# A change to a kernel

A Trainium2 kernel in raw Bass. Each change is traced through the code before it is run; then its result is given, and at the end why.

## The inputs

From the reference program:

~~~python
D_MODEL = 2048
BATCH = 1
SEQ = 128
DEPTH = 1
DEC_BATCH = 1
DEC_SEQ = 512
PAST_LEN = 128
GRID_W = 64
D_RNN = 1024
RNN_BLOCKS = 8
RNN_BS = D_RNN // RNN_BLOCKS
CONV_W = 4
CONV_LEFT = 2
LRU_C = 8.0
N_HEADS = 8
HD = 64
VD = 2 * HD
QK_W = N_HEADS * 2 * HD
ATT_W = N_HEADS * VD
Q_BLOCK = 128
ROPE_BASE = 10000.0
ROPE_AXIS_DIM = HD // 2
N_EXPERTS = 16
D_EXPERT = 1024
EC_FACTOR = 2
EPS = 1e-6
IN_COLS = 2 * D_RNN + 2 * QK_W + ATT_W + 2 * D_MODEL
SPLITS = (D_RNN, 2 * D_RNN, 2 * D_RNN + QK_W, 2 * D_RNN + 2 * QK_W, 2 * D_RNN + 2 * QK_W + ATT_W)
kernel_name = 'hybrid_diffusion_rglru_diffattn_ec'
~~~

The reference program's inputs, by name, type and shape:

~~~text
x_prompt: float32 [1, 128, 2048]
x_sample: float32 [1, 512, 2048]
cache_k: float32 [1, 1, 128, 8, 128]
cache_v: float32 [1, 1, 128, 8, 128]
state_rnn: float32 [1, 1, 2, 1024]
c: float32 [1, 2048]
c_ctx: float32 [2048]
w_mod: float32 [1, 2048, 12288]
b_mod: float32 [1, 12288]
g_pre1: float32 [1, 2048]
g_post1: float32 [1, 2048]
g_pre2: float32 [1, 2048]
g_post2: float32 [1, 2048]
w_in: float32 [1, 2048, 9216]
conv_w: float32 [1, 4, 1024]
conv_b: float32 [1, 1024]
lru_wr: float32 [1, 2, 8, 128, 128]
lru_br: float32 [1, 2, 1024]
lru_wi: float32 [1, 2, 8, 128, 128]
lru_bi: float32 [1, 2, 1024]
lru_lam: float32 [1, 2, 1024]
lam_q1: float32 [1, 64]
lam_k1: float32 [1, 64]
lam_q2: float32 [1, 64]
lam_k2: float32 [1, 64]
g_sub: float32 [1, 128]
w_a_out: float32 [1, 1024, 2048]
w_b_out: float32 [1, 1024, 2048]
w_o: float32 [1, 2048, 2048]
w_router: float32 [1, 2048, 16]
w_e_gate: float32 [1, 16, 2048, 1024]
w_e_up: float32 [1, 16, 2048, 1024]
w_e_down: float32 [1, 16, 1024, 2048]
~~~

## The kernel

This version passes the check below. Parts that the changes do not touch are left out, as marked.

~~~python
from contextlib import ExitStack
import numpy as np
import concourse.bass as bass
from concourse import mybir
F32 = mybir.dt.float32
F32R = mybir.dt.float32r
U32 = mybir.dt.uint32
ALU = mybir.AluOpType
ACT = mybir.ActivationFunctionType
AX = mybir.AxisListType
P = 128
D = 2048
N_LAT, N_CTX = 512, 128
N_TOK = N_LAT + N_CTX
TT = N_TOK // P
HALF = N_TOK // 2
KT = D // P
# ... lines 18 to 23 left out
D_EXP = 1024
# ... lines 25 to 31 left out
NRAW = 4
NHL = 2
INC = 32
NEH = 3
NSLOT = 8
UNITS = 24
QUADS = [8, 2, 8, 8, 4, 8, NE * 6]
# ... lines 39 to 49 stand in the diff
    row, col = (pos // GRID_W).astype(np.float32), (pos % GRID_W).astype(np.float32)
    axis = HD // 2
    inv = (np.float32(10000.0) ** (-np.arange(0, axis, 2, dtype=np.float32) / np.float32(axis))).astype(np.float32)
    ang = np.concatenate([row[:, None] * inv, col[:, None] * inv], axis=-1).astype(np.float32)
# ... lines 54 to 56 left out
class Own:
    def __init__(self, eng, sem):
        self.eng, self.sem, self.n, self.off = eng, sem, 0, 0
    def done(self, ins):
        ins.then_inc(self.sem, 1)
        self.n += 1
    def settle(self):
        self.eng.wait_ge(self.sem, self.n + self.off)
    def enter(self, it, per):
        self.start, self.per, self.off = self.n, per, it * per
    def leave(self, count):
        assert self.n - self.start == self.per, (self.n - self.start, self.per)
        self.n, self.off = self.start + count * self.per, 0
def trunk(nc, a, out_ctx, out_lat, out_k, out_v, out_state):
    ctx = ExitStack()
    with ctx:
        base = -(-nc.sbuf_base // 64) * 64
        top = {"at": base}
        def at(name, shape, dt, offset):
            size = int(np.prod(shape[1:])) * 4
            assert offset % 32 == 0 and offset + size <= nc.sbuf_usable_end, (name, offset, size)
            return nc.alloc_sbuf_tensor_at(name, shape, dt, offset=offset)
# ... lines 79 to 82 left out
        def sem(name):
            return ctx.enter_context(nc.semaphore(name))
        def dram(name, shape):
            return nc.dram_tensor(name, shape, F32).ap()
        UB = D * 4
        raw_at = area(NRAW * UB)
        raw = at("raw", [P, NRAW, D], F32, raw_at)
        split_at = area(NHL * UB)
        w_hi = at("w_hi", [P, NHL, D], F32R, split_at)
        w_lo = at("w_lo", [P, NHL, D], F32R, area(NHL * UB))
# ... lines 93 to 99 left out
        misc = at("misc", [P, 32], F32, area(128))
        stats = at("stats", [P, 64], F32, area(256))
        state_col = at("state_col", [P, 2 * NB], F32, area(64))
        eps_col, lam_col, gsub_col, ones_col = (misc[:, i:i + 1] for i in range(4))
        s0 = top["at"]
        s_end = nc.sbuf_usable_end
        PLACED = {}
        def place(at0, items):
            o, made = at0, {}
            for name, shape, dt in items:
                made[name] = at(name, shape, dt, o)
                PLACED[name] = o
                o += -(-int(np.prod(shape[1:])) * 4 // 64) * 64
            assert o <= s_end, (o, s_end)
            return made
        zT = at("zT", [P, KT, N_TOK], F32, rb)
# ... lines 116 to 137 stand in the diff
                       ("q_in", [P, N_TOK], F32),
                       ("q", [P, N_TOK], F32), ("k", [P, N_TOK], F32),
                       ("k_all", [P, PAST + N_TOK], F32),
                       ("k_past", [P, P], F32), ("k_new", [P, P], F32), ("v", [P, TT + 1, P], F32),
# ... lines 142 to 148 left out
        reg1 = PLACED["probs"]
        L = place(reg1, [(n, [P, N_TOK], F32) for n in
                         ("lr0", "la0", "ld0", "lr1", "la1", "li0", "li1", "ld1")])
        mix = at("mix", [P, KT, N_TOK], F32, s0)
        lg = misc[:, 8:24]
        G = place(s0 + KT * N_TOK * 4, [("gate", [P, 2, 2, N_TOK], F32), ("mix_b", [P, N_TOK], F32)])
        t_out = at("t_out", [P, TT, D], F32, s0)
        late = s0 + TT * UB + 6016
# ... lines 157 to 195 left out
        assert raw2_at + 3 * UB <= rb + KT * N_TOK * 4
# ... lines 197 to 200 left out
        assert PLACED["idx_e"] + 64 <= late, PLACED["idx_e"] - s0 - TT * UB
        state_rows = at("state_rows", [2 * NB, P], F32, rb + UB)
        ps = ctx.enter_context(nc.psum_tensor("ps", [P, 8, 512], F32))
# ... lines 204 to 209 left out
        d_f = dram("d_f", [N_TOK, D])
        raw_loaded = [sem(f"raw_loaded{i}") for i in range(2 * NRAW)]
        mod_loaded = [sem(f"mod_loaded{i}") for i in range(NMOD)]
        hi_ready = sem("hi_ready")
        lo_ready = sem("lo_ready")
        halves_used = sem("halves_used")
        phase = sem("phase")
        pool_own, dve_own, act_own = sem("pool_own"), sem("dve_own"), sem("act_own")
        par_loaded, x_lat_loaded, x_ctx_loaded = sem("par_loaded"), sem("x_lat_loaded"), sem("x_ctx_loaded")
        S = {n: sem(n) for n in (
            "const_set", "c_loaded", "rows_turned", "cols_ready", "c_act", "c_ready", "small_dve", "small_act",
            "lam_val", "lam_spread",
            "sqrt_x", "xn_ready", "x_turned", "xt_act", "xt_dve", "b_loaded", "m_row_ready", "m_stored",
            "zero_stored", "row_act", "mod_used", "mod_hi", "mod_lo", "mod_summed", "rows3_turned", "a1_ready", "tok_hi", "tok_lo",
            "bank_done", "bank_taken", "v_stored", "in_a_done", "in_taken", "in_stored",
            "rope_loaded", "xr_loaded", "lruw_loaded", "gr_loaded", "q_loaded", "k_loaded", "kp_loaded",
# ... lines 226 to 237 left out
            "aff_ready", "affT_done",
            "affT_taken", "top_ready", "topT_done", "wr_loaded",
            "idx_ready", "gathered", "xsT_done", "xs_hi_done", "xs_lo_done", "silu_done", "up_half", "hid_done", "hidT_done",
# ... lines 241 to 247 stand in the diff
                 "y_done": ("x2_ready", TT)}
        for name, (early, _) in LATER.items():
            S[name] = S[early]
        CREDIT = {"mod_used": KT, "m_row_ready": 1, "bank_taken": TT, "v_free": 1, "in_taken": 2, "stage_free": 2,
# ... lines 252 to 256 left out
        def wait(eng, name, value):
            eng.wait_ge(S[name], value + (LATER[name][1] if name in LATER else CREDIT.get(name, 0)))
        def used(n):
            return 2 * n + 2 * NHL
        def half_of(p):
            return slice(p * 1024, (p + 1) * 1024)
        def split_hi(act, quad, j, fine=False):
            quad, j = quad + j // NRAW, j % NRAW
            u = quad * NRAW + j
            act.wait_ge(raw_loaded[j], (quad + 1) * INC)
            for p in range(2 if fine else 1):
                act.wait_ge(halves_used, 2 * u + (p + 1 if fine else 2))
                s = half_of(p) if fine else slice(0, D)
                act.activation(w_hi[:, j % NHL, s], raw[:, j, s], ACT.Copy).then_inc(hi_ready, 1 if fine else 2)
        def split_lo(dve, quad, j, fine=False):
            quad, j = quad + j // NRAW, j % NRAW
            u = quad * NRAW + j
            for p in range(2 if fine else 1):
                dve.wait_ge(hi_ready, 2 * u + (p + 1 if fine else 2))
                s = half_of(p) if fine else slice(0, D)
                dve.tensor_tensor(w_lo[:, j % NHL, s], raw[:, j, s], w_hi[:, j % NHL, s].bitcast(F32),
                                  ALU.subtract).then_inc(lo_ready, 1 if fine else 2)
        def raw_slot(k):
            j = k % NSLOT
            return raw[:, j, :] if j < NRAW else (raw2[:, 1, :], raw2[:, 2, :], raw3[:], raw2[:, 0, :])[j - NRAW]
        def exp_loads(e, k):
            return (Q_EXP * INC if k % NSLOT < NRAW else 0) + (UNITS // NSLOT * e + k // NSLOT + 1) * 16
        def exp_unit(e, k):
            return Q_EXP * NRAW + e * UNITS + k
        def exp_split_hi(act, e, k):
            first = isinstance(e, int) and e == 0 and k < NEH
            act.wait_ge(raw_loaded[k % NSLOT], exp_loads(e, k))
            act.wait_ge(halves_used, used(Q_EXP * NRAW) if first else 2 * exp_unit(e, k))
            act.activation(we_hi[:, k % NEH, :], raw_slot(k), ACT.Copy).then_inc(hi_ready, 2)
        def exp_split_lo(dve, e, k):
            dve.wait_ge(hi_ready, 2 * exp_unit(e, k) + 2)
            TTn = dve.tensor_tensor
            TTn(we_lo[:, k % NEH, :], raw_slot(k), we_hi[:, k % NEH, :].bitcast(F32), ALU.subtract
# ... lines 295 to 308 stand in the diff
            else:
                eng.sem_inc(phase, 1)
            eng.wait_ge(phase, 4 * k)
        def o_banks(ps_, c):
            return (3 * (c % 2), 3) if ps_ == 0 else (2 * (c % 2), 2)
        def o_bank_wait(eng, ps_, c, i):
# ... lines 315 to 317 left out
            else:
                eng.wait_ge(halves_used, used((Q_O + 4 * ps_ + c + 1) * 4))
# ... lines 320 to 331 left out
        def _(sp):
            def load(quad, j, parts):
                sp.wait_ge(lo_ready, 2 * (quad * NRAW + j + 1))
                for dst, src in parts:
                    sp.dma_start(dst, src).then_inc(raw_loaded[j], INC // 2)
# ... lines 337 to 355 left out
            def mod_tiles(g, n):
                for k in range(MOD_FROM[n], MOD_FROM[n] + MOD_TILES[n]):
                    if k >= NMOD:
                        wait(sp, "mod_used", g * KT + k + 1 - NMOD)
# ... lines 360 to 363 left out
                    sp.dma_start(mod_raw[:, k % NMOD, :], w_mod[k * P:(k + 1) * P, (g + 2) * D:(g + 3) * D]
                                 ).then_inc(mod_loaded[k % NMOD], 16)
# ... lines 366 to 379 left out
            sp.wait_ge(halves_used, used(Q_AB * 4))
# ... lines 381 to 415 left out
            def expert(e):
                for k in range(UNITS):
                    u, first = exp_unit(e, k), isinstance(e, int) and k < NSLOT
                    if not first:
                        sp.wait_ge(lo_ready, 2 * u - 6)
                    elif k < NRAW:
                        sp.wait_ge(lo_ready, 2 * u + 2)
                    elif k == 4:
                        sp.wait_ge(halves_used, used(Q_EXP * 4))
# ... lines 425 to 428 left out
                    if k < KT:
                        src = (wg, wu)[k // 8][bass.ds(e * D + k % 8 * 2 * P, 2 * P), :].rearrange(
                            "(p j) f -> p (j f)", j=2)
                    else:
                        src = wd[bass.ds(e * D_EXP + (k - KT) * P, P), :]
                    sp.dma_start(raw_slot(k), src).then_inc(raw_loaded[k % NSLOT], 16)
# ... lines 435 to 437 left out
            for v in range(2):
                sp.wait_ge(lo_ready, 2 * NRAW + 2 * (exp_unit(NE - 1, KT + v) + 1))
                sp.dma_start(G2[:, v, :], row(d_vec[4 + v:5 + v, :])).then_inc(S["g2_loaded"], 16)
        @block.gpsimd
        def _(pool):
            give(pool, "v_free", "stage_free", "g_stage_free", "k_new_free", "o_n_free", "ye_free")
            def plain():
                pool.sem_inc(S["passed"], 1)
# ... lines 446 to 448 left out
            def flat(x):
                return x.rearrange("(r p) -> r p", p=P)
            def heads(x):
                return x.rearrange("t h e -> t (h e)")
            r2 = A["rows2"]
            loads = [(r2[0:32, :], a["conv_w"][0].rearrange("t (b p) -> (t b) p", p=P)),
                     (r2[32:40, :], flat(a["conv_b"][0])),
                     (r2[40:56, :], a["lru_br"][0].rearrange("d (b p) -> (d b) p", p=P)),
                     (r2[56:72, :], a["lru_bi"][0].rearrange("d (b p) -> (d b) p", p=P)),
# ... lines 458 to 463 stand in the diff
                pool.dma_start(dst, src).then_inc(par_loaded, 16)
# ... lines 465 to 475 stand in the diff
                               ).then_inc(S["v_stored"], 16)
                stored("v_stored", c * 32 + 32, "v_free")
            for u in range(32):
# ... lines 479 to 481 left out
                if u % 8 == 7:
                    g = u // 8
                    pool.wait_ge(S["mod_summed"], g + 1)
                    pool.dma_start(m_row2[:], a["b_mod"][0:1, (g + 2) * D:(g + 3) * D].to_broadcast([2, D])
                                   ).then_inc(S["b_loaded"], 16)
                    wait(pool, "m_row_ready", g + 3)
                    pool.dma_start(d_mod[:, (g + 2) * D:(g + 3) * D], m_row2[:]).then_inc(S["m_stored"], 16)
            pool.wait_ge(S["zero_stored"], TT * 16)
            change(pool, 2, False)
            def load_head(h):
# ... lines 492 to 495 left out
                turns = (("k", "k_turn", 24, "k_loaded"), ("q_in", "q_turn", 16, "q_loaded"))
# ... lines 497 to 544 left out
            for i, (g, gain) in enumerate(((4, "g_pre2"), (2, "g_post1"), (5, "g_post2"))):
                for v in range(2):
                    sl = slice(32 * i + 16 * v, 32 * i + 16 * v + 16)
                    pool.dma_start(vec_rows[sl, :], flat(d_mod[v, g * D:(g + 1) * D])).then_inc(S["vrow_loaded"], 16)
                    pool.dma_start(gain_rows[sl, :], flat(a[gain][0])).then_inc(S["vrow_loaded"], 16)
# ... lines 550 to 565 left out
            def x_tile(q):
                t = ORDER[q]
                src = a["x_sample"][0][t * P:(t + 1) * P, :] if t < TT - 1 else a["x_prompt"][0]
                pool.dma_start(x_t[:, q % 2, :], src).then_inc(S[f"xt_loaded{q % 2}"], 16)
            def bcast(x):
                return x.to_broadcast([P, D])
            pool.wait_ge(halves_used, used((Q_O + 4) * 4))
# ... lines 573 to 589 left out
            def gather(e):
                pool.wait_ge(S["idx_ready"], e + 1)
                plain()
# ... lines 593 to 595 left out
            def scatter(e):
                wait(pool, "ye_ready", 2 * e + 2)
                plain()
                pool.indirect_dma_start(d_f, bass.IndirectOffsetOnAxis(T["sidx"][0:CAP, 0:1], 0), E["ye"][0:CAP, :],
                                        None, compute_op=ALU.add).then_inc(S["scattered"], 16)
                stored("scattered", (e + 1) * 16, "ye_free")
            gather(0)
            with pool.Fori(0, NE - 1) as e:
                gather(e + 1)
                scatter(e)
            scatter(NE - 1)
            change(pool, 5, False)
        @block.scalar
        def _(act):
# ... lines 610 to 630 stand in the diff
                act.activation(stats[:, 8 + t:9 + t], stats[:, t:t + 1], ACT.Sqrt, bias=eps_col, scale=1.0 / D
                               ).then_inc(S["sqrt_x"], 1)
            def take_x(t):
                for kq in (0, 2):
                    act.wait_ge(S["x_turned"], 4 * t + kq + 1)
                    act.activation(xT[:, 4 * kq:4 * kq + 4, t * P:(t + 1) * P],
                                   ps[:, 4 + kq, :].rearrange("p (k n) -> p k n", k=4), ACT.Copy
                                   ).then_inc(S["xt_act"], 1)
            def tokens(k):
                for v, s in ((0, slice(0, N_LAT)), (1, slice(N_LAT, N_TOK))):
                    own.done(act.activation(xT[:, k, s], xT[:, k, s], ACT.Identity, scale=A["A1"][:, v, k:k + 1],
# ... lines 642 to 668 stand in the diff
                for k in range(4 * kq, 4 * kq + 4):
                    if k % 8 == 0:
                        act.wait_ge(S["a1_ready"], k // 8 + 1)
                    tokens(k)
                split_hi(act, Q_V, kq + 1)
            act.wait_ge(S["small_dve"], 1)
            act.activation(A["lams"][0:1, 2:4], A["lams"][0:1, 0:2], ACT.Exp).then_inc(S["small_act"], 1)
            act.wait_ge(S["small_dve"], 2)
            act.activation(A["sp_b"][:], A["sp_a"][:], ACT.Exp, scale=-1.0).then_inc(S["small_act"], 1)
            for kq in range(4):
                split_hi(act, Q_V + 1, kq + 1)
            for u in range(32):
                split_hi(act, Q_IN + u // 4, u % 4 + 1)
                act.wait_ge(S["in_a_done"], u + 1)
                wait(act, "stage_free", u - 1)
                act.activation(stage[:, u % 2, 0:HALF], ps[:, 5, 0:HALF], ACT.Copy).then_inc(S["in_taken"], 1)
                act.wait_ge(halves_used, used(u + Q_IN * 4 + 1))
                act.activation(stage[:, u % 2, HALF:N_TOK], ps[:, 6, 0:HALF], ACT.Copy).then_inc(S["in_taken"], 1)
                if u % 8 == 6:
                    wait(act, "mod_used", (u // 8 + 1) * KT)
                    act.activation(acc_hi[:], mod_acc[:], ACT.Copy).then_inc(S["mod_hi"], 1)
            change(act, 2)
            att = C["att"]
            with act.Fori(0, NH) as h:
                def take(j, half):
# ... lines 694 to 696 left out
                    else:
                        act.wait_ge(halves_used, used(h * 4 + Q_GATE * 4 + j + 1))
                    act.activation(C["g_stage"][:, j % 2, half * HALF:(half + 1) * HALF], ps[:, 5 + half, 0:HALF],
                                   ACT.Copy).then_inc(S["gate_taken"], 1)
# ... lines 701 to 715 left out
                def exps(qt):
# ... lines 717 to 721 left out
                    for c in range(2):
                        if qt < TT - 1:
                            dst, src = halves(C["probs"][:, qt % 2, c, :]), ps[:, 2 * c:2 * c + 2, 0:HALF]
                        else:
                            dst, src = C["probs"][:, qt % 2, c, 0:P], ps[:, 2 * c, 0:P]
# ... lines 727 to 729 left out
                def take_T(qt):
# ... lines 731 to 738 left out
                    else:
                        act.activation(C["pT_ctx"][:], ps[:, 4, 0:P], ACT.Copy).then_inc(S["pdT_taken"], 1)
# ... lines 741 to 779 left out
            def branch(k):
# ... lines 781 to 784 left out
                act.activation(hi[:, k, :], zT[:, k, :], ACT.Copy).then_inc(S["split_in_hi"], 1)
# ... lines 786 to 796 left out
            for x, cols in ((hiA, slice(NB_, N_TOK)), (hiB, slice(0, NB_))):
                for k in range(KT):
                    act.activation(x[:, k, :], mix[:, k, cols], ACT.Copy).then_inc(S["split_in_hi"], 1)
# ... lines 800 to 815 left out
            def square(q):
                t = ORDER[q]
                act.wait_ge(S["x2_ready"], q + 1)
                if q >= 2:
                    act.wait_ge(S[f"h2_stored{q % 2}"], q // 2 * 16)
                own.done(act.activation(h2[:, q % 2, :], t_out[:, t, :], ACT.Square, accum_out=stats[:, 48 + t:49 + t]))
                own.settle()
                act.activation(stats[:, 48 + t:49 + t], stats[:, 48 + t:49 + t], ACT.Sqrt, bias=eps_col, scale=1.0 / D
                               ).then_inc(S["x2_sqrt"], 1)
            def take_x2(q, banks):
                dst = x2T[q // 4]
# ... lines 827 to 870 left out
            def take_xs(e, par):
                b = 4 * par
                act.wait_ge(S["xsT_done"], 2 * e + 1)
                act.activation(xs_hi[:, 0:12, :].rearrange("p (b k) n -> p b (k n)", b=2), ps[:, b + 1:b + 3, 0:6 * CAP],
                               ACT.Copy).then_inc(S["xs_hi_done"], 1)
                act.wait_ge(S["xsT_done"], 2 * e + 2)
                act.activation(xs_hi[:, 12:16, :].rearrange("p k n -> p (k n)"), ps[:, b + 3, 0:4 * CAP],
                               ACT.Copy).then_inc(S["xs_hi_done"], 1)
            def expert(e, par, last):
                a_, b_ = 4 * par, 4 - 4 * par
                for k in range(NEH, UNITS + (0 if last else NEH)):
# ... lines 882 to 885 left out
                    if k == 10:
                        act.wait_ge(halves_used, used(exp_unit(e, 8)))
                        act.activation(E["hid"][0:CAP, :].rearrange("p (b n) -> p b n", b=2), ps[0:CAP, a_:a_ + 2, :],
                                       ACT.Silu).then_inc(S["silu_done"], 1)
                    if k == 17:
                        for h in range(2):
                            act.wait_ge(S["hidT_done"], 2 * e + h + 1)
                            act.activation(hid_hi[:, 4 * h:4 * h + 4, :].rearrange("p k n -> p (k n)"),
                                           ps[:, (a_, b_)[h], 0:4 * CAP], ACT.Copy).then_inc(S["hidT_hi"], 1)
                    if k == 19 and not last:
                        take_xs(e + 1, 1 - par)
                act.wait_ge(halves_used, used(exp_unit(e, UNITS)))
# ... lines 898 to 907 left out
            for t in range(TT):
                act.dma_start(Z["f"][:, t, :], d_f[t * P:(t + 1) * P, :]).then_inc(S[f"f_loaded{min(t, 2)}"], 16)
# ... lines 910 to 917 left out
            for t in range(TT):
                wait(act, "y_done", t + 1)
                dst = out_lat[0, t * P:(t + 1) * P, :] if t < TT - 1 else out_ctx[0]
                act.dma_start(dst, Z["f"][:, t, :]).then_inc(S["y_out"], 16)
            wait(act, "state_row", 1)
            act.dma_start(out_state[0, 0].rearrange("d (b p) -> (d b) p", p=P), state_rows[:]
                          ).then_inc(S["state_stored"], 16)
            act.wait_ge(S["y_out"], TT * 16)
            wait(act, "state_stored", 16)
        @block.vector
        def _(dve):
            give(dve, "m_row_ready", "bank_taken", "o_ready", "mix_done", "ye_ready")
            dve.sem_inc(lo_ready, 2 * NRAW)
            own = Own(dve, dve_own)
            TS, TTn, STT = dve.tensor_scalar, dve.tensor_tensor, dve.scalar_tensor_tensor
            dve.memset(eps_col, EPS)
            dve.memset(mean_mat[:], 1.0 / P)
            dve.memset(A["ones_row"][:], 1.0).then_inc(S["const_set"], 1)
            own.done(dve.memset(A["ones2"][:], 0.0))
            own.settle()
            own.done(dve.memset(A["ones2"][:, 0:4:3], 1.0))
# ... lines 939 to 949 stand in the diff
                own.settle()
                TS(A["diag"][:, t % 2, :], ident[:], stats[:, 16 + t:17 + t], None, ALU.mult).then_inc(S["xn_ready"], 1)
            def take_x(t):
                for kq in (1, 3):
                    dve.wait_ge(S["x_turned"], 4 * t + kq + 1)
                    dve.tensor_copy(xT[:, 4 * kq:4 * kq + 4, t * P:(t + 1) * P],
                                    ps[:, 4 + kq, :].rearrange("p (k n) -> p k n", k=4)).then_inc(S["xt_dve"], 1)
            def mod_columns(g, h):
                dve.wait_ge(S["rows3_turned"], 2 * g + h + 1)
# ... lines 959 to 992 stand in the diff
            dve.sem_inc(S["mod_used"], CREDIT["mod_used"])
            leave(dve)
            def take_values(c):
                wait(dve, "v_free", c)
                for t in range(TT):
                    if t < TT - 1:
                        dve.wait_ge(S["bank_done"], c * (TT - 1) + t + 1)
                    else:
                        dve.wait_ge(halves_used, used((Q_V + c + 1) * 4))
                    dve.tensor_copy(v_stage[:, t, :], ps[:, t, :]).then_inc(S["bank_taken"], 1)
            for kq in range(4):
# ... lines 1004 to 1012 stand in the diff
            dve.tensor_reduce(A["lams"][0:1, 0:2], A["lamp"][:], AX.X, ALU.add).then_inc(S["small_dve"], 1)
            dve.wait_ge(S["small_act"], 1)
            own.done(TTn(A["lams"][0:1, 4:5], A["lams"][0:1, 2:3], A["lams"][0:1, 3:4], ALU.subtract))
            own.settle()
            TS(A["lams"][0:1, 5:6], A["lams"][0:1, 4:5], LAM_INIT, None, ALU.add).then_inc(S["lam_val"], 1)
            lam16, sa, sb_, sc_, sd = A["cols2"][:, 72:88], A["sp_a"][:], A["sp_b"][:], A["sp_c"][:], A["sp_d"][:]
# ... lines 1019 to 1022 left out
            own.done(TS(sd, sb_, 2.0, None, ALU.add))
# ... lines 1024 to 1052 left out
            def mod_tile(g, k):
                slot = k % NMOD
                per_group = (KT - slot + NMOD - 1) // NMOD
                dve.wait_ge(mod_loaded[slot], 16 * (g * per_group + k // NMOD + 1))
                if k:
                    own.settle()
                for v in range(2):
                    w, c = mod_raw[:, slot, :], A["sc"][:, v * KT + k:v * KT + k + 1]
                    if k == 0:
                        last = TS(mod_acc[:, v, :], w, c, None, ALU.mult)
                    else:
                        last = STT(mod_acc[:, v, :], w, c, mod_acc[:, v, :], ALU.mult, ALU.add)
                    if v == 0:
                        own.done(last)
                own.settle()
                last.then_inc(S["mod_used"], 1)
                wait(dve, "mod_used", g * KT + k + 1)
# ... lines 1070 to 1078 left out
            def mod_row2(g):
                dve.wait_ge(S["b_loaded"], (g + 1) * 16)
                m = m_row2[:].rearrange("p (b n) -> p b n", b=4)
                TTn(m, ps[0:2, 0:4, :], m, ALU.add).then_inc(S["m_row_ready"], 1)
# ... lines 1083 to 1120 left out
            def head(h, final):
                split_lo(dve, Q_GATE + h, 1)
                dve.wait_ge(S["rope_loaded"], 16)
                def rotate(i, x, turned, loaded, dst):
# ... lines 1125 to 1127 left out
                    dve.tensor_copy(dst[:, N_LAT:], x[:, N_LAT:]).then_inc(S["qk_ready"], 1)
                    dve.wait_ge(S["rot_read"], h * 2 + i + 1)
                    own.settle()
                    TTn(dst[:, 0:N_LAT], x[:, 0:N_LAT], turned[:], ALU.add).then_inc(S["qk_ready"], 1)
# ... lines 1132 to 1137 left out
                def lru_square(d):
# ... lines 1139 to 1142 left out
                    STT(ld, ld, 1.0, lr, ALU.add, ALU.mult).then_inc(S["lru_q"], 1)
# ... lines 1144 to 1174 left out
                def row_max(qt):
                    dve.wait_ge(S["score_done"], h * TT + qt + 1)
                    for c in range(2):
                        src = ps[:, 2 * c:2 * c + 2, 0:HALF] if qt < TT - 1 else ps[:, 2 * c, 0:P]
# ... lines 1179 to 1182 left out
                def differ(qt):
# ... lines 1184 to 1193 left out
                    STT(p1, p1, att[:, 20:21], p2, ALU.mult, ALU.subtract).then_inc(S["pd_ready"], 1)
# ... lines 1195 to 1277 left out
            def first_norm(ps_):
                ts = ((2, 5), (0, 2))[ps_]
                sl = slice(40 + ts[0], 40 + ts[1])
                dve.tensor_reduce(stats[:, sl], stats[:, 16 + 4 * ts[0]:16 + 4 * ts[1]].rearrange("p (t c) -> p t c", c=4),
                                  AX.X, ALU.add).then_inc(S["rs1_sum"], 1)
# ... lines 1283 to 1285 left out
            def residual(q):
# ... lines 1287 to 1291 left out
                STT(x, x, stats[:, 40 + t:41 + t], x_t[:, q % 2, :], ALU.mult, ALU.add).then_inc(S["x2_ready"], 1)
# ... lines 1293 to 1299 left out
            def second_shift(q):
                own.settle()
                TTn(h2[:, q % 2, :], h2[:, q % 2, :], shift[:], ALU.add).then_inc(S["h2_ready"], 1)
# ... lines 1303 to 1343 left out
            def merge_best():
# ... lines 1345 to 1354 left out
                TTn(f, f, idxf_a[:, ::-1], ALU.add).then_inc(S["top_ready"], 1)
# ... lines 1356 to 1405 left out
            def take_xs(e, par):
# ... lines 1407 to 1409 left out
                TTn(lo_, ps[:, b + 1:b + 3, 0:6 * CAP], hi_.bitcast(F32), ALU.subtract).then_inc(S["xs_lo_done"], 1)
                dve.wait_ge(S["xs_hi_done"], 2 * e + 2)
                hi_, lo_ = (x[:, 12:16, :].rearrange("p k n -> p (k n)") for x in (xs_hi, xs_lo))
                TTn(lo_, ps[:, b + 3, 0:4 * CAP], hi_.bitcast(F32), ALU.subtract).then_inc(S["xs_lo_done"], 1)
            def expert(e, par, last):
                a_, b_ = 4 * par, 4 - 4 * par
                for k in range(NEH, UNITS + (0 if last else NEH)):
# ... lines 1417 to 1420 left out
                    if k == 17:
                        dve.wait_ge(S["silu_done"], e + 1)
                        for h in range(2):
                            if h == 0:
                                dve.wait_ge(S["up_half"], e + 1)
                            else:
                                dve.wait_ge(halves_used, used(exp_unit(e, KT)))
# ... lines 1428 to 1448 left out
                dve.wait_ge(halves_used, used(exp_unit(e, UNITS)))
# ... lines 1450 to 1461 left out
            for t in range(TT):
# ... lines 1463 to 1466 left out
                own.done(STT(f, f, stats[:, 16 + t:17 + t], G2[:, int(t == TT - 1), :], ALU.mult, ALU.mult))
                own.settle()
                TTn(f, f, t_out[:, t, :], ALU.add).then_inc(S["y_done"], 1)
            wait(dve, "state_turned", 1)
            dve.tensor_copy(state_rows[:], ps[0:16, 0, 0:P]).then_inc(S["state_row"], 1)
        @block.tensor
        def _(pe):
# ... lines 1474 to 1481 stand in the diff
                    if t:
                        pe.wait_ge(S[("xt_act", "xt_dve")[kq % 2]], 2 * (t - 1) + kq // 2 + 1)
                    for k in range(4 * kq, 4 * kq + 4):
# ... lines 1485 to 1499 stand in the diff
                    else:
                        pe.wait_ge(S["row_act"], g + 1)
                    for k in range(8):
                        last = turn(ps[:, 4 + 2 * h, 4 * k:4 * k + 4], A[f"m_row{g}"][:, (8 * h + k) * P:(8 * h + k + 1) * P], 4)
# ... lines 1504 to 1522 stand in the diff
                    unit_wait(pe, quad, kq)
                    for kk in range(4):
                        k = 4 * kq + kk
                        tok_wait(k)
                        s = slice(kk * 512, (kk + 1) * 512)
                        for t in range(TT):
                            if k == 0:
                                first_bank_free(t)
                            ts = slice(t * P, (t + 1) * P)
                            last = three(pe, ps[:, t, :], hi[:, k, ts], lo[:, k, ts], w_hi[:, kq % 2, s],
                                         w_lo[:, kq % 2, s], k == 0, k == KT - 1)
                            if k == KT - 1 and t < TT - 1:
                                last.then_inc(out_sem, 1)
                    last.then_inc(halves_used, 2)
            for c in range(2):
                wide(Q_V + c, c, lambda t: wait(pe, "bank_taken", c * TT + t + 1 - TT), S["bank_done"],
# ... lines 1539 to 1551 left out
            def sum_mod(g):
                pe.wait_ge(S["mod_lo"], (g + 1) * 2)
                wait(pe, "m_row_ready", g + 2)
# ... lines 1555 to 1561 left out
            pe.wait_ge(S["const_set"], 2)
            with pe.Fori(0, 4) as g:
                for n in range(8):
                    unit_wait(pe, Q_IN + g * 2 + n // 4, n % 4)
                    for half in range(2):
                        wait(pe, "in_taken", (g * 8 + n) * 2 + half - 1)
                        last = unit_piece(n % 4, half, range(KT), 5 + half)
                        last.then_inc(*((S["in_a_done"], 1) if half == 0 else (halves_used, 2)))
# ... lines 1570 to 1573 left out
            def head(h, steps):
                def keys():
# ... lines 1576 to 1579 left out
                    turn(ps[:, 7, 0:P], C["k"][:, N_LAT:]).then_inc(S["kt_done"], 1)
# ... lines 1581 to 1638 left out
                for piece in range(32):
# ... lines 1640 to 1645 left out
                    if part == 3:
                        last.then_inc(*((S["gate_a_done"], 1) if half == 0 else (halves_used, 2)))
# ... lines 1648 to 1656 left out
            with pe.Fori(0, 4) as i:
                for j in range(4):
                    unit_wait(pe, Q_AB + i, j)
                    wait(pe, "mix_done", i * 4 + j - 1)
                    for br in range(2):
# ... lines 1662 to 1672 left out
                        last.then_inc(*((S["ab_a"], 1) if br == 0 else (halves_used, 2)))
            leave(pe)
            wait(pe, "mix_done", KT)
            def o_unit(ps_, c, kq):
# ... lines 1677 to 1693 left out
                last.then_inc(halves_used, 2)
# ... lines 1695 to 1826 left out
~~~

## The check

Each version is built for the chip and then run in the instruction-level simulator with its race detector on. The run must end, and the outputs must be finite and agree with the reference within bounds. A version can fail by a data race, a semaphore race, a deadlock, NaN or inf, wrong values, a read of memory that it has not written, or a refusal by the build. The simulator fills memory that was never written with NaN and refuses most reads of bytes that still belong to an earlier tile.

## Change 1, to the kernel above

~~~diff
--- before.py
+++ after.py
@@ -39,11 +39,15 @@
 Q_MOD, Q_V, Q_IN, Q_GATE, Q_AB, Q_O, Q_EXP = (sum(QUADS[:i]) for i in range(7))
 CW, CB, BR, BI, LAM_, H0, NEG = 0, 4, 5, 7, 9, 11, 13
 NPRM = 15
-N_PAR = 11
+N_PAR = 13
 PER_HEAD = 44
 NMOD = 3
 MOD_TILES = (3, 3, 3, 3, 2, 2, 0, 0)
 MOD_FROM = [sum(MOD_TILES[:n]) for n in range(8)]
+X_LOAD = (1, 4, 8, 13, 17)
+X_SQUARE = (6, 11, 16, 22, 26)
+X_DIAG = (7, 12, 17, 23, 27)
+X_TAKE = (10, 15, 20, 26, 30)
 ORDER = (4, 2, 3, 0, 1)
 def rope_tables():
     pos = np.arange(N_LAT)
@@ -116,22 +120,23 @@
         x_in = at("x_in", [P, TT, D], F32, ra)
         xT = at("xT", [P, KT, N_TOK], F32, rb)
         A = place(s0, [("m_row0", [4, D], F32), ("m_row1", [4, D], F32), ("junk0", [P, D], F32),
-                       ("zero", [P, D], F32), ("rows1", [80, P], F32), ("rows2", [105, P], F32),
-                       ("cols1", [P, 80], F32), ("cols2", [P, 105], F32),
+                       ("zero", [P, D], F32), ("rows1", [32, P], F32), ("rows2", [105, P], F32),
+                       ("rows3", [48, P], F32), ("cols1", [P, 32], F32), ("cols_b", [P, 48], F32), ("cols2", [P, 105], F32),
                        ("cols3", [P, 64], F32), ("sc", [P, 32], F32), ("lamv", [1, 4, 64], F32),
                        ("lamp", [1, 2, 64], F32), ("lams", [1, 8], F32), ("ones_row", [1, P], F32),
                        ("sp_a", [P, 16], F32), ("sp_b", [P, 16], F32), ("sp_c", [P, 16], F32),
                        ("sp_d", [P, 16], F32), ("A1", [P, 2, KT], F32), ("ones2", [P, 4], F32)])
-        A["diag"] = at("diag", [P, 2, P], F32, s0 + 50048 + 256)
-        c_hl = at("c_hl", [P, KT, 4], F32R, s0 + 50048)
         sel = at("sel", [P, 2, 2], F32R, PLACED["ones2"] + 64)
         mod_at = PLACED["ones2"] + 128
         mod_raw = at("mod_raw", [P, NMOD, D], F32, mod_at)
+        w3_hi, w3_lo = at("w3_hi", [P, D], F32R, mod_at), at("w3_lo", [P, D], F32R, mod_at + UB)
+        c_hl = at("c_hl", [P, KT, 4], F32R, mod_at + 2 * UB)
+        A["diag"] = at("diag", [P, 2, P], F32, mod_at + 2 * UB + 256)
         mod_acc = at("mod_acc", [P, 2, D], F32, s0 + 15360)
         acc_hi = at("acc_hi", [P, 2, D], F32R, mod_at)
         acc_lo = [at("acc_lo0", [P, D], F32R, mod_at + 2 * UB), at("acc_lo1", [P, D], F32R, s0)]
         m_row2 = at("m_row2", [2, D], F32, s0)
-        assert s0 + 15360 + 2 * UB <= PLACED["rows1"] and PLACED["ones2"] + 64 <= s0 + 50048
+        assert s0 + 15360 + 2 * UB <= PLACED["rows1"] and mod_at + NMOD * UB <= s_end
         v_stage = at("v_stage", [P, TT, 512], F32, s0)
         stage = at("stage", [P, 2, N_TOK], F32, s0 + TT * 512 * 4)
         C = place(s0, [("rope", [P, 2, N_LAT], F32), ("k_turn", [P, N_LAT], F32), ("q_turn", [P, N_LAT], F32),
@@ -241,7 +246,7 @@
             "hidT_hi", "hidT_lo", "val_set", "ye_ready", "scattered", "g2_loaded",
             "f_loaded0", "f_loaded1", "f_loaded2", "y_out", "passed", "v_free",
             "stage_free", "g_stage_free", "k_new_free", "o_n_free", "ye_free")}
-        LATER = {"state_turned": ("rows_turned", 2), "state_row": ("cols_ready", 2), "state_stored": ("c_loaded", 80),
+        LATER = {"state_turned": ("rows_turned", 2), "state_row": ("cols_ready", 1), "state_stored": ("c_loaded", 48),
                  "rrows_turned": ("rows3_turned", 4), "bias_in": ("lam_val", 1), "bias_out": ("lam_spread", 1),
                  "swr_ready": ("a1_ready", 2), "o_squared": ("o_sq", NH), "rcols_ready": ("prm_set", NH),
                  "rs1_sum": ("small_dve", 2), "rs1_sqrt": ("small_act", 2), "f_sqrt": ("sqrt_x", TT),
@@ -295,14 +300,19 @@
                 ).then_inc(lo_ready, 2)
         def unit_wait(pe, quad, j):
             pe.wait_ge(lo_ready, 2 * NRAW + 2 * (quad * NRAW + j + 1))
-        def by_halves(pe, u, slot, out, c, start, stop):
+        def mod_w(m):
+            return ((w_hi[:, 0, :], w_lo[:, 0, :]), (w_hi[:, 1, :], w_lo[:, 1, :]), (w3_hi[:], w3_lo[:]))[m % 3]
+        def tile_hi(act, m):
+            act.wait_ge(raw_loaded[m % NRAW], (m // NRAW + 1) * INC)
             for p in range(2):
-                pe.wait_ge(lo_ready, 2 * NRAW + 2 * u + p + 1)
-                for n in (2 * p, 2 * p + 1):
-                    s = slice(n * 512, (n + 1) * 512)
-                    pe.matmul(out[:, n, :], c, w_lo[:, slot, s], start=start, stop=False)
-                    last = pe.matmul(out[:, n, :], c, w_hi[:, slot, s], start=False, stop=stop)
-                last.then_inc(halves_used, 1)
+                if 2 * m + p > 1:
+                    act.wait_ge(halves_used, 2 * m + p - 1)
+                act.activation(mod_w(m)[0][:, half_of(p)], raw[:, m % NRAW, half_of(p)], ACT.Copy).then_inc(hi_ready, 1)
+        def tile_lo(dve, m):
+            for p in range(2):
+                dve.wait_ge(hi_ready, 2 * m + p + 1)
+                dve.tensor_tensor(mod_w(m)[1][:, half_of(p)], raw[:, m % NRAW, half_of(p)],
+                                  mod_w(m)[0][:, half_of(p)].bitcast(F32), ALU.subtract).then_inc(lo_ready, 1)
         def change(eng, k, drained=True):
             if drained:
                 eng.drain().then_inc(phase, 1)
@@ -458,6 +468,7 @@
                      (r2[72:88, :], a["lru_lam"][0].rearrange("d (b p) -> (d b) p", p=P)),
                      (r2[88:104, :], a["state_rnn"][0, 0].rearrange("d (b p) -> (d b) p", p=P)),
                      (r2[104:105, :], a["g_sub"])]
+            loads += [(A["rows3"][0:16, :], flat(a["g_pre1"][0])), (A["rows3"][16:48, :], flat(a["b_mod"][0, 0:2 * D]))]
             loads += [(A["lamv"][0:1, i, :], a[n]) for i, n in enumerate(("lam_q1", "lam_q2", "lam_k1", "lam_k2"))]
             assert len(loads) == N_PAR
             for dst, src in loads:
@@ -465,11 +476,11 @@
             pool.memset(A["zero"][:], 0.0).then_inc(pool_own, 1)
             pool.wait_ge(pool_own, 1)
             leave(pool)
-            for t in range(TT):
-                pool.dma_start(d_f[t * P:(t + 1) * P, :], A["zero"][:]).then_inc(S["zero_stored"], 16)
-            with pool.Fori(0, 2) as c:
+            for c in range(2):
                 wait(pool, "bank_taken", TT * (c + 1))
-                plain()
+                if c == 0:
+                    for t in range(TT):
+                        pool.dma_start(d_f[t * P:(t + 1) * P, :], A["zero"][:]).then_inc(S["zero_stored"], 16)
                 pool.dma_start(d_v[:, bass.ds(c * 512, 512)].rearrange("(t p) n -> p t n", p=P), v_stage[:]
                                ).then_inc(S["v_stored"], 16)
                 pool.dma_start(heads(out_v[0, 0])[:, bass.ds(c * 512, 512)], v_stage[:, TT - 1, :]
@@ -610,21 +621,18 @@
             give(act, "in_taken", "gate_taken", "pdT_taken")
             own = Own(act, act_own)
             r1 = A["rows1"]
-            for dst, src in ((r1[0:16, :], a["c"][0]), (r1[16:32, :], a["c_ctx"]), (r1[32:48, :], a["g_pre1"][0]),
-                             (r1[48:80, :], a["b_mod"][0, 0:2 * D])):
+            for dst, src in ((r1[0:16, :], a["c"][0]), (r1[16:32, :], a["c_ctx"])):
                 act.dma_start(dst, src.rearrange("(r p) -> r p", p=P)).then_inc(S["c_loaded"], 16)
             act.dma_start(ident[:], a["ident"]).then_inc(S["c_loaded"], 16)
-            split_hi(act, Q_MOD, 0)
+            act.wait_ge(S["const_set"], 1)
+            act.activation(misc[:, 4:5], eps_col, ACT.Silu)
             act.wait_ge(S["cols_ready"], 1)
-            act.activation(A["sc"][:], A["cols1"][:, 0:32], ACT.Silu).then_inc(S["c_act"], 1)
+            act.activation(A["sc"][:], A["cols1"][:], ACT.Silu).then_inc(S["c_act"], 1)
             act.wait_ge(S["c_act"], 1)
             act.activation(c_hl[:, :, 0:2], A["sc"][:].rearrange("p (v k) -> p k v", v=2), ACT.Copy).then_inc(S["c_act"], 1)
+            tile_hi(act, 0)
             def square(t):
-                if t == 0:
-                    act.wait_ge(x_lat_loaded, (TT - 1) * 16)
-                    act.wait_ge(S["const_set"], 1)
-                if t == TT - 1:
-                    act.wait_ge(x_ctx_loaded, 16)
+                act.wait_ge(*((x_lat_loaded, (t + 1) * 16) if t < TT - 1 else (x_ctx_loaded, 16)))
                 own.settle()
                 own.done(act.activation(A["junk0"][:], x_in[:, t, :], ACT.Square, accum_out=stats[:, t:t + 1]))
                 own.settle()
@@ -642,27 +650,27 @@
                                             bias=A["cols3"][:, 32 * v + k:32 * v + k + 1]))
                 own.settle()
                 act.activation(hi[:, k, :], xT[:, k, :], ACT.Copy).then_inc(S["tok_hi"], 1)
-            for k in range(KT):
-                split_hi(act, Q_MOD, k + 1, fine=True)
-                if k >= 4 and k % 2 == 0 and (k - 4) // 2 < TT:
-                    t = (k - 4) // 2
+            def mod_half(g):
+                act.wait_ge(halves_used, used((Q_MOD + g * 4 + 4) * 4))
+                act.activation(A[f"m_row{g}"][:, 1024:2048].rearrange("p (b n) -> p b n", b=2), ps[0:4, 2:4, :], ACT.Copy
+                               ).then_inc(S["row_act"], 1)
+            for m in range(1, 2 * KT + 1):
+                if m < 2 * KT:
+                    tile_hi(act, m)
+                else:
+                    split_hi(act, Q_V, 0, fine=True)
+                if m in X_LOAD:
+                    t = X_LOAD.index(m)
                     if t < TT - 1:
                         act.dma_start(x_in[:, t, :], a["x_sample"][0][t * P:(t + 1) * P, :]).then_inc(x_lat_loaded, 16)
                     else:
                         act.dma_start(x_in[:, t, :], a["x_prompt"][0]).then_inc(x_ctx_loaded, 16)
-            def mod_half(g):
-                act.wait_ge(halves_used, used((Q_MOD + g * 4 + 4) * 4))
-                b = 6 - 4 * g
-                act.activation(A[f"m_row{g}"][:, 1024:2048].rearrange("p (b n) -> p b n", b=2), ps[0:4, b:b + 2, :], ACT.Copy
-                               ).then_inc(S["row_act"], 1)
-            for k in range(KT):
-                split_hi(act, Q_MOD + 4, k + 1, fine=True)
-                if k == 0:
+                if m == KT:
                     mod_half(0)
-                if k % 3 == 0 and k < 3 * TT:
-                    square(k // 3)
-                if k % 3 == 0 and k:
-                    take_x(k // 3 - 1)
+                if m in X_SQUARE:
+                    square(X_SQUARE.index(m))
+                if m in X_TAKE:
+                    take_x(X_TAKE.index(m))
             mod_half(1)
             leave(act)
             for kq in range(4):
@@ -939,11 +947,11 @@
             own.settle()
             dve.tensor_copy(sel[:], A["ones2"][:].rearrange("p (v m) -> p v m", v=2)).then_inc(S["const_set"], 1)
             dve.wait_ge(S["rows_turned"], 1)
-            dve.tensor_copy(A["cols1"][:], ps[:, 7, 0:80]).then_inc(S["cols_ready"], 1)
+            dve.tensor_copy(A["cols1"][:], ps[:, 7, 0:32]).then_inc(S["cols_ready"], 1)
             dve.wait_ge(S["c_act"], 2)
             TTn(c_hl[:, :, 2:4], A["sc"][:].rearrange("p (v k) -> p k v", v=2), c_hl[:, :, 0:2].bitcast(F32), ALU.subtract
                 ).then_inc(S["c_ready"], 1)
-            split_lo(dve, Q_MOD, 0)
+            tile_lo(dve, 0)
             def norm_diagonal(t):
                 dve.wait_ge(S["sqrt_x"], t + 1)
                 own.done(dve.reciprocal(stats[:, 16 + t:17 + t], stats[:, 8 + t:9 + t]))
@@ -959,34 +967,39 @@
                 r = ps[:, 4 + 2 * h, 0:32].rearrange("p (k r) -> p r k", r=4)
                 n = 16 * g + 8 * h
                 dst = A["cols3"][:].rearrange("p (v n) -> p v n", v=2)[:, :, n:n + 8]
-                own.done(TTn(dst, r[:, 0:2, :], A["cols1"][:, None, 48 + n:56 + n].to_broadcast([P, 2, 8]), ALU.add))
+                own.done(TTn(dst, r[:, 0:2, :], A["cols_b"][:, None, 16 + n:24 + n].to_broadcast([P, 2, 8]), ALU.add))
                 own.settle()
                 own.done(TTn(dst, r[:, 2:4, :], dst, ALU.add))
                 if g:
                     own.settle()
-                    STT(A["A1"][:, :, 8 * h:8 * h + 8], dst, 1.0, A["cols1"][:, None, 32 + 8 * h:40 + 8 * h].to_broadcast([P, 2, 8]),
+                    STT(A["A1"][:, :, 8 * h:8 * h + 8], dst, 1.0, A["cols_b"][:, None, 8 * h:8 * h + 8].to_broadcast([P, 2, 8]),
                         ALU.add, ALU.mult).then_inc(S["a1_ready"], 1)
             def tokens(k):
                 dve.wait_ge(S["tok_hi"], k + 1)
                 TTn(lo[:, k, :], xT[:, k, :], hi[:, k, :].bitcast(F32), ALU.subtract).then_inc(S["tok_lo"], 1)
             def mod_half(g):
                 dve.wait_ge(halves_used, used((Q_MOD + g * 4 + 4) * 4) - 1)
-                b = 4 - 4 * g
-                dve.tensor_copy(A[f"m_row{g}"][:, 0:1024].rearrange("p (b n) -> p b n", b=2), ps[0:4, b:b + 2, :]
+                dve.tensor_copy(A[f"m_row{g}"][:, 0:1024].rearrange("p (b n) -> p b n", b=2), ps[0:4, 0:2, :]
                                 ).then_inc(S["m_row_ready"], 1)
-            for k in range(KT):
-                split_lo(dve, Q_MOD, k + 1, fine=True)
-            for k in range(KT):
-                split_lo(dve, Q_MOD + 4, k + 1, fine=True)
-                if k == 0:
+            for m in range(1, 2 * KT + 1):
+                if m < 2 * KT:
+                    tile_lo(dve, m)
+                else:
+                    split_lo(dve, Q_V, 0, fine=True)
+                if m == 6:
+                    dve.wait_ge(S["rows_turned"], 2)
+                    own.done(dve.tensor_copy(A["cols_b"][:], ps[:, 4, 0:48]))
+                    own.done(dve.tensor_copy(A["cols2"][:], ps[:, 5, 0:105]))
+                    own.settle()
+                if m == KT:
                     mod_half(0)
-                if k == 1:
+                if m == X_DIAG[3]:
                     mod_columns(0, 0)
                     mod_columns(0, 1)
-                if k % 3 == 1 and k < 3 * TT:
-                    norm_diagonal(k // 3)
-                if k % 3 == 0 and k:
-                    take_x(k // 3 - 1)
+                if m in X_DIAG:
+                    norm_diagonal(X_DIAG.index(m))
+                if m in X_TAKE:
+                    take_x(X_TAKE.index(m))
             mod_half(1)
             mod_columns(1, 0)
             mod_columns(1, 1)
@@ -1004,9 +1017,6 @@
                 for k in range(4 * kq, 4 * kq + 4):
                     tokens(k)
                 split_lo(dve, Q_V, kq + 1)
-            dve.wait_ge(S["rows_turned"], 2)
-            dve.tensor_copy(A["cols2"][:], ps[:, 5, 0:105]).then_inc(S["cols_ready"], 1)
-            dve.wait_ge(S["cols_ready"], 2)
             dve.wait_ge(par_loaded, N_PAR * 16)
             own.done(TTn(A["lamp"][:], A["lamv"][:, 0:2, :], A["lamv"][:, 2:4, :], ALU.mult))
             own.settle()
@@ -1474,8 +1484,8 @@
             pe.sem_inc(halves_used, 2 * NHL)
             def turn(out, in_, n=P):
                 return pe.transpose(out, in_, ident[0:n, 0:n])
-            pe.wait_ge(S["c_loaded"], 80)
-            turn(ps[:, 7, 0:80], A["rows1"][:], 80).then_inc(S["rows_turned"], 1)
+            pe.wait_ge(S["c_loaded"], 48)
+            turn(ps[:, 7, 0:32], A["rows1"][:], 32).then_inc(S["rows_turned"], 1)
             def turn_x(t):
                 pe.wait_ge(S["xn_ready"], t + 1)
                 for kq in range(4):
@@ -1485,15 +1495,21 @@
                         last = pe.matmul(ps[:, 4 + kq, (k % 4) * P:(k % 4 + 1) * P], x_in[:, t, k * P:(k + 1) * P],
                                          A["diag"][:, t % 2, :], start=True, stop=True)
                     last.then_inc(S["x_turned"], 1)
-            def mod_group(g, after=()):
-                b = 4 - 4 * g
-                for k in range(KT):
-                    by_halves(pe, Q_MOD * NRAW + g * KT + k, k % 2, ps[0:4, b:b + 4, :], c_hl[:, k, :], k == 0, k == KT - 1)
-                    if k in after:
-                        after[k]()
+            def mod_tile(m):
+                w = mod_w(m)
+                for p in range(2):
+                    pe.wait_ge(lo_ready, 2 * NRAW + 2 * m + p + 1)
+                    if m == KT and p == 0:
+                        wait(pe, "m_row_ready", 1)
+                    if m == KT and p == 1:
+                        pe.wait_ge(S["row_act"], 1)
+                    for n in (2 * p, 2 * p + 1):
+                        s = slice(n * 512, (n + 1) * 512)
+                        pe.matmul(ps[0:4, n, :], c_hl[:, m % KT, :], w[1][:, s], start=(m % KT == 0), stop=False)
+                        last = pe.matmul(ps[0:4, n, :], c_hl[:, m % KT, :], w[0][:, s], start=False, stop=(m % KT == KT - 1))
+                    last.then_inc(halves_used, 1)
             def turn_rows(g):
-                if g:
-                    pe.wait_ge(S["xt_act"], 2 * TT)
+                pe.wait_ge(S["xt_act"], (6, 2 * TT)[g])
                 for h in range(2):
                     if h == 0:
                         wait(pe, "m_row_ready", g + 1)
@@ -1504,19 +1520,22 @@
                     last.then_inc(S["rows3_turned"], 1)
             def turn_parameters():
                 pe.wait_ge(par_loaded, N_PAR * 16)
-                pe.wait_ge(S["xt_dve"], 2 * TT)
+                turn(ps[:, 4, 0:48], A["rows3"][:], 48)
                 turn(ps[:, 5, 0:105], A["rows2"][:], 105).then_inc(S["rows_turned"], 1)
             def spread_lambda():
                 pe.wait_ge(S["lam_val"], 1)
                 pe.matmul(ps[:, 7, 0:1], A["ones_row"][:], A["lams"][0:1, 5:6], start=True, stop=True
                           ).then_inc(S["lam_spread"], 1)
             pe.wait_ge(S["c_ready"], 1)
-            mod_group(0)
-            turns = {3 * t + 2: (lambda t=t: turn_x(t)) for t in range(TT)}
-            turns[1] = lambda: turn_rows(0)
-            mod_group(1, turns)
+            for m in range(2 * KT):
+                mod_tile(m)
+                if m == 3:
+                    turn_parameters()
+                if m in X_DIAG:
+                    turn_x(X_DIAG.index(m))
+                if m == X_TAKE[2]:
+                    turn_rows(0)
             turn_rows(1)
-            turn_parameters()
             leave(pe)
             def wide(quad, c, first_bank_free, out_sem, tok_wait):
                 for kq in range(4):
~~~

### Trace

1. The hunks in order.
- Constants: `N_PAR` 13; schedules `X_LOAD`, `X_SQUARE`, `X_DIAG`, `X_TAKE`.
- Layout: `rows1` shrinks; `rows3` and `cols_b` are new; `w3_hi`, `w3_lo`, `c_hl` and `diag` sit in the `mod_raw` area.
- `LATER`: `state_row` base 1, `state_stored` base 48.
- `by_halves` is replaced by `mod_w`, `tile_hi` and `tile_lo`, with three weight slots (`m % 3`).
- Pool: two more parameter loads; zero stores move into an unrolled `c` loop.
- Activation: `c_loaded` drops to three loads, an early Silu is added, `square` waits per tile, and one loop runs `m` 1..32.
- Vector: `cols1` is 32 wide, `cols_b`/`cols2` are copied at m=6, one loop; the later `cols2` copy goes.
- Tensor: both modulation groups use banks 0-3; transposes are interleaved at `X_DIAG`, `X_TAKE[2]` and m=3.

2. Layout in bytes from s0. `m_row0`, `m_row1`, `junk0`, `zero` end at 32768. `rows1` to 33280, `rows2` to 33792, `rows3` to 34304, `cols1` to 34432, `cols_b` to 34624, `cols2` to 35072, `cols3` to 35328, `sc` to 35456, `lamv` to 36480, `lamp` to 36992, `lams` to 37056, `ones_row` to 37568, the four `sp_` to 37824, `A1` to 37952. So `ones2` is at 37952, `sel` at 38016 and `mod_at` is 38080. `w3_hi` fills 38080..46272, `w3_lo` to 54464, `c_hl` 256 bytes to 54720, `diag` 1024 bytes to 55744, inside `mod_raw`, which ends at 62656. None overlap each other. `15360 + 2 * UB` = 31744 is below `rows1` at 32768. The waits before the first `mod_raw` loads are among left-out SP lines; the old `c_hl` also lay inside `mod_raw`, but the ordering line is not printed.

3. Do three slots disagree with the old counters? The Tensor engine starts `halves_used` at 4. Tile m half p replaces tile m-3 half p, whose use brings the count to 4+2(m-3)+p+1 = 2m+p-1, exactly the wait. m=1 asks 1 and 2, m=2 asks 3 and 4, all met by the initial 4. m=16 p=0 asks 31, that is, tile 13's first half. m=31 p=1 asks 62, tile 28's second half. At m=32, `split_hi(act, Q_V, 0, fine=True)` asks 65 and 66; slot 0 was last used by tile 30, which gives 65 and 66. Unit 33 asks 68, tile 31 complete, which held slot 1. `tile_lo` waits 2m+p+1 on `hi_ready`, and the matmul waits 8+2m+p+1 on `lo_ready`. All closed.

4. Raw slots: SP waits 2(u+1) on `lo_ready`, which equals 8+2(u-4)+2, tile u-4 finished. `tile_hi` waits (m//4+1)*32, the full increments of both parts. Closed.

5. Do parameter counts agree? `rows2` takes seven loads, `rows3` two, `lamv` four: 13. The three `c_loaded` transfers give 48. `cols_ready` is now incremented once before `state_row`, matching base 1. The Vector engine waits `rows_turned` 2 at m=6; the Tensor engine produces it after tile 3, with no dependence on m=6. No cycle.

6. Banks. Tile 16 half 0 overwrites banks 0,1 only after `m_row_ready` from the Vector copy; half 1 waits `row_act` 1 for banks 2,3. The copies wait 35 and 36 on `halves_used`, the two halves of tile 15. Parameter transposes use banks 4,5 and are read under `own.done` and `settle` before `norm_diagonal(0)` at m=7 raises `xn_ready`, which gates `turn_x(0)`. `turn_rows(0)` at m=20 writes banks 4 and 6 after `xt_act` 6, the two Activation takes of tiles 0, 1 and 2. `mod_columns` at m=23 precedes `norm_diagonal(3)`, whose `settle` covers its reads, before `turn_x(3)`. The first group's reads are therefore safe.

7. Interleave cycles. Tile 0: square m=6, diagonal m=7, take m=10. Middle tile 2: 16, 17, 20. Last: 26, 27, 30. Each producer precedes the consumer's `m`, and Activation at tile m depends only on Tensor tile m-3: tile_hi(7) needs tile 4, before the turn at 7; tile_hi(10) needs tile 7 half 0, also before that turn. `diag` slot reuse at tile 2 follows `take_x(0)` and `take_x(1)`. No deadlock appears.

8. The x loads. The old `square(0)` waited `(TT - 1) * 16` = 64, the whole total of the four loads. The new line is `act.wait_ge(*((x_lat_loaded, (t + 1) * 16) if t < TT - 1 else (x_ctx_loaded, 16)))`. What is in flight at each wait? Activation issues tile 0 at m=1 and tile 1 at m=4, both with `.then_inc(x_lat_loaded, 16)`. At m=6 it waits for 16 with both outstanding. At m=11 it waits for 32 with tiles 0,1,2 issued (m=8). At m=16 it waits for 48 with tile 3 issued at m=13. Only t=3, waiting for 64 at m=22, names the whole total.

9. Does anything order load 1 after load 0? No wait on `x_lat_loaded` stands between m=1 and m=4; the intervening waits concern `raw_loaded` and `halves_used`, fed by other transfers. Same-queue issue does not help: the Trainium skill's "DMA: Bandwidth & Descriptors" page states that completion is not FIFO per issuing engine, and that with two DMAs in flight on one semaphore a threshold can pass before the earlier one has landed because the later one's engine increments fill the count. A value of 16 can be, say, 10 increments from tile 0 and 6 from tile 1. The wait in `square(0)` can thus be met by different increments, and the `Square` can read `x_in[:, 0, :]` before its bytes landed. The question stays open in the code: a semaphore race, with an unordered read behind it.

10. Remaining places. The Pool loop becomes Python-level; `bank_taken` 5 and 10 still precede the `v_stage` reads. `zero` overlaps `mod_acc` (24576..31744), and its reads now start later; the Vector lines guarding `mod_acc` are left out, so nothing is concluded. The early Silu reads `eps_col` after `const_set` 1 and writes misc column 4, outside the four named columns and `lg`.

11. Ranking: the weight rotation, banks and counts hold. The partial-count waits on `x_lat_loaded` are present on every build and are met at `square(0)`, near the start. The likely failure is a semaphore race reported there; the doubt is whether the detector treats loads issued from one queue as ordered.

Verdict before the run: it fails with a semaphore race (chance of passing: 13 in 100).

### Result

The version failed with a semaphore race.

~~~text
SemaphoreRace: Activation (I-2094) waits for semaphore $119 x_lat_loaded >= 16, which can be met by Activation (I-2066) (incremented it to 16) and also by Activation (I-2082) (incremented it to 32): on hardware the wait may pass after either.
~~~

## Trying a fix

Steps 8 and 9 found it: `x_lat_loaded` >= 16 in `square(0)` is met by the load issued at m=1 (I-2066, to 16) or m=4 (I-2082, to 32). Each later latent-tile load must be ordered after the earlier increments, which also mends waits 32 and 48.

~~~diff
--- before.py
+++ after.py
@@ -662,4 +662,6 @@
                 if m in X_LOAD:
                     t = X_LOAD.index(m)
+                    if 0 < t < TT - 1:
+                        act.wait_ge(x_lat_loaded, t * 16)
                     if t < TT - 1:
                         act.dma_start(x_in[:, t, :], a["x_sample"][0][t * P:(t + 1) * P, :]).then_inc(x_lat_loaded, 16)
~~~

Loads 1, 2 and 3 now start only after 16, 32 and 48 have arrived, so each increment follows every increment counted before it, and no threshold has two sources. Each new wait concerns a load that Activation has already issued, so no cycle arises, and no semaphore or byte is added. The context load has its own semaphore. The remaining doubt is a second fault behind the first, likely around left-out guards of `mod_raw`, `zero` or `plain`. Chance of passing: 78 in 100.

The patched version passed the check.

The run confirms that the three waits remove the reported race; the patched version was not run on a chip. The patch cures the fault and keeps the new schedule and the per-tile waits in `square`. It gives up overlap among the four latent-tile loads: each starts only when the one before has landed, and Activation may block at m=4, 8 and 13. The forecast's doubt about left-out guards was a guess, and no second fault showed. The word "must" before the patch is too strict: a later load that is ordered after the partial wait would be safe for that wait too.

## Why change 1 failed

Among DMAs that each add 16 to one semaphore, an increment that a wait did not count is safe only when it is ordered after that wait or after the increments that the wait counted. The race detector's message shows the breach; the Trainium skill's DMA page gives the reason. Before the change, `square(0)` waited for `(TT - 1) * 16`, the total of all four loads. A chip could meet the fault: `Square` could read stale `x_in`.

The trace in hindsight. The forecast was right, and by the real cause, found in steps 8 and 9.

Step 7 is false in "Activation at tile m depends only on Tensor tile m-3": at m=16 `mod_half(0)` waits for 36, tile 15 complete. Its "tile_hi(10) needs tile 7 half 0" is only part of the need: p=1 asks for 20, tile 7's second half. Neither closes a cycle: tile 15 does not need that copy, and tile 7 comes before the turn.

Step 9 is wrong that `halves_used` is fed by other transfers: matmuls on the Tensor engine raise it. Its point stands, since neither `raw_loaded` nor `halves_used` counts the x loads.

The result settles the doubt in step 11 for these loads: the increments that loads from one queue make to one semaphore, with no wait between them, are not taken as ordered. Steps 2 and 10 left the waits before the first `mod_raw` loads and the guards of `mod_acc` open on left-out lines; the patched version keeps those parts and passes.

To carry over. When a wait asks for less than the total of several DMAs on one semaphore, as when a wait for the total becomes a wait per transfer, check that each DMA it does not count is issued after that wait has passed or after the counted transfers have landed.
